# A change to a kernel

A Trainium2 kernel in raw Bass. Each change is traced through the code before it is run; then its result is given, and at the end why.

## The inputs

From the reference program:

~~~python
D_MODEL = 2048
BATCH = 1
SEQ = 256
DEPTH = 1
CHUNK = 64
N_MEM = 256
POOL_WINDOWS = (2, 4, 8, 16)
POOL_GROUPS = len(POOL_WINDOWS)
POOL_WIDTH = D_MODEL
POOL_GROUP_DIM = POOL_WIDTH // POOL_GROUPS
SSD_EXPAND = 2
SSD_INNER = SSD_EXPAND * D_MODEL
SSD_HEAD_DIM = 64
SSD_HEADS = SSD_INNER // SSD_HEAD_DIM
SSD_GROUPS = 8
SSD_STATE = 128
SSD_CONV = 4
SSD_CONV_DIM = SSD_INNER + 2 * SSD_GROUPS * SSD_STATE
N_BRANCH = 2
IN_COLS = POOL_WIDTH + SSD_INNER + SSD_CONV_DIM + SSD_HEADS + N_BRANCH * D_MODEL
X_HEADS = 4
X_HEAD_DIM = 128
X_WIDTH = X_HEADS * X_HEAD_DIM
D_FF = 5632
EPS = 1e-6
kernel_name = "hybrid_pool_ssd_macaron_sandwich_block"
~~~

The reference program's inputs, by name, type and shape:

~~~text
x: float32 [1, 256, 2048]
mem: float32 [1, 256, 2048]
ffn1_pre_g: float32 [1, 2048]
ffn1_w1: float32 [1, 2048, 5632]
ffn1_w3: float32 [1, 2048, 5632]
ffn1_w2: float32 [1, 5632, 2048]
ffn1_post_g: float32 [1, 2048]
mix_pre_g: float32 [1, 2048]
w_in: float32 [1, 2048, 16448]
b_gate: float32 [1, 4096]
pool_w: float32 [1, 4, 512, 512]
pool_scale: float32 [1, 2048]
w_pool_out: float32 [1, 2048, 2048]
conv_w: float32 [1, 4, 6144]
conv_b: float32 [1, 6144]
dt_bias: float32 [1, 64]
a_log: float32 [1, 64]
d_skip: float32 [1, 64]
ssd_norm_g: float32 [1, 4096]
w_ssd_out: float32 [1, 4096, 2048]
w_mix_out: float32 [1, 2048, 2048]
mix_post_g: float32 [1, 2048]
xattn_pre_g: float32 [1, 2048]
mem_norm_g: float32 [1, 2048]
w_q: float32 [1, 2048, 512]
w_k: float32 [1, 2048, 512]
w_v: float32 [1, 2048, 512]
w_xo: float32 [1, 512, 2048]
xattn_post_g: float32 [1, 2048]
ffn2_pre_g: float32 [1, 2048]
ffn2_w1: float32 [1, 2048, 5632]
ffn2_w3: float32 [1, 2048, 5632]
ffn2_w2: float32 [1, 5632, 2048]
ffn2_post_g: float32 [1, 2048]
~~~

## The kernel

This version passes the check below. Parts that the changes do not touch are left out, as marked.

~~~python
from contextlib import ExitStack
import concourse.bass as bass
from concourse import mybir
ALU = mybir.AluOpType
ACT = mybir.ActivationFunctionType
F32 = mybir.dt.float32
F32R = mybir.dt.float32r
BF16 = mybir.dt.bfloat16
AX = mybir.AxisListType
P = 128
RING = 4
AHEAD = 3
CK = 2
NCOL = 512
# ... lines 15 to 21 left out
def hybrid_block(nc, x, mem, ffn1_pre_g, ffn1_w1, ffn1_w3, ffn1_w2, ffn1_post_g, mix_pre_g, w_in, b_gate,
# ... lines 23 to 26 left out
    _, S, D = x.shape
    DFF = ffn1_w1.shape[2]
    INNER = w_ssd_out.shape[1]
    CONV = conv_w.shape[2]
    HEADS = dt_bias.shape[1]
    GROUPS = (CONV - INNER) // 2 // P
    HPG = HEADS // GROUPS
    T = S // P
    KD = D // P
    M = NCOL // P
    NJ = D // NCOL
    NP = DFF // NCOL
    CD = KD // CK
    CF = DFF // P // CK
    CI = INNER // P // CK
# ... lines 42 to 83 left out
    def first(name):
        return jobs[name][1]
# ... lines 86 to 92 left out
    def row_count(name):
        return 1 + [n for n in row_users if slot(n) == slot(name)].index(name)
    areas = {0: [], 1: []}
    for q in range(4):
        areas[q % 2].append(("pre0", q))
    areas[0] += [("hidden", 0, NP - 1)]
    for q in range(4):
        areas[q % 2].append(("pre1", q))
# ... lines 101 to 108 stand in the diff
    areas[1] += ["score1", "probT1"]
    for q in range(4):
        areas[q % 2].append(("pre3", q))
    areas[0] += [("hidden", 1, NP - 1)]
    def use(k, name):
        return areas[k].index(name) + 1
    split_kinds = ("pre0", "pre1", "pre2", "pre3", "hidden", "merged", "mem")
    splits = {k: [n for n in areas[k] if isinstance(n, tuple) and n[0] in split_kinds] for k in (0, 1)}
    def high_use(k, name):
        return sum(1 if n[0] in ("hidden", "merged") else 2 for n in splits[k][:splits[k].index(name) + 1])
    with ExitStack() as ctx:
        def at(name, kb, shape, dt=F32):
            return nc.alloc_sbuf_tensor_at(name, shape, dt, offset=BASE + int(kb * KB))
# ... lines 122 to 124 left out
        res = at("res", 48, [P, T, D])
        uh = at("uh", 64, [P, KD, S], F32R)
        ul = at("ul", 80, [P, KD, S], F32R)
        hidh = at("hidh", 96, [P, DFF // P, S], F32R)
# ... lines 129 to 135 stand in the diff
        mixl = at("mixl", 112, [P, KD, S], F32R)
        poolh = at("poolh", 128, [P, M, S], F32R)
        pooll = at("pooll", 132, [P, M, S], F32R)
# ... lines 139 to 145 left out
        yn = at("yn", 96, [P, INNER // P, S])
# ... lines 147 to 152 left out
        csb = at("csb", 152, [P, HPG, T, P])
        xc = at("xc", 160, [P, M, S])
        X = at("X", 164, [P, T, NCOL])
# ... lines 156 to 161 stand in the diff
        dtw = at("dtw", 184, [P, 8, HEADS])
        DTR, AB, EX, LG = 0, 2, 4, 6
        cst = at("cst", 168, [P, P])
# ... lines 165 to 169 left out
        ynh = at("ynh", 128, [P, INNER // P, S], F32R)
        ynl = at("ynl", 96, [P, INNER // P, S], F32R)
        sig_b = at("sig_b", 160, [P, T, D])
        memh = at("memh", 96, [P, KD, S], F32R)
# ... lines 174 to 179 stand in the diff
        prob = at("prob", 156, [P, T, X_HEADS, S])
        probT = at("probT", 164, [P, T, X_HEADS, S])
        oh = at("oh", 172, [P, M, S], F32R)
# ... lines 183 to 188 left out
        cols = at("cols", 205.5, [P, 368])
# ... lines 190 to 198 left out
        G_COL = {"pre0": 0, "pre1": KD, "pre2": 2 * KD, "pre3": 3 * KD, "mem": 4 * KD}
        PS_COL, NG_COL, CW_COL, CB_COL = 5 * KD, 6 * KD, 8 * KD, 8 * KD + 192
        J = ctx.enter_context(nc.psum_tensor("J", [P, 2, T, NCOL], F32))
        A = ctx.enter_context(nc.psum_tensor("A", [P, 2, T, NCOL], F32))
# ... lines 203 to 206 left out
        def area(k):
            return A[:, k].rearrange("p t (a n) -> p (t a) n", n=S)
        cs_dram = nc.dram_tensor("cs_dram", [T, HEADS, P], F32).ap()
        def sem(name):
            return ctx.enter_context(nc.semaphore(name))
# ... lines 212 to 218 left out
        t_ready = [sem("t_ready0"), sem("t_ready1")]
        t_high = [sem("t_high0"), sem("t_high1")]
        t_moved = [sem("t_moved0"), sem("t_moved1")]
# ... lines 222 to 230 left out
        turned_ready = sem("turned_ready")
        hid_loaded = sem("hid_loaded")
# ... lines 233 to 257 left out
        gated = sem("gated")
        y_squares = sem("y_squares")
# ... lines 260 to 266 stand in the diff
        max_ready = sem("max_ready")
        probs = sem("probs")
# ... lines 269 to 273 left out
        o_high = sem("o_high")
        o_low = sem("o_low")
# ... lines 276 to 288 stand in the diff
            return before + name[-1]
        HALVES = {("down", 0, NJ - 1): 3, "v": 1, ("xo", NJ - 1): CX, ("down", 1, NJ - 1): 3}
        def half(name):
            return list(HALVES).index(name) + 1
        def panel(w, k, col):
            return w[k * CK * P:(k + 1) * CK * P, col].rearrange("(k p) n -> p k n", p=P)
        C1 = D + INNER
# ... lines 296 to 299 left out
        def _(sp):
            sp.dma_start(ident[:], identity).then_inc(ident_loaded, 16)
            chunk = [0]
            def load(src, i=None, per=0, view=None, top=False):
                c = chunk[0]
                r = c % RING
                if i is not None or c >= RING:
                    sp.wait_ge(low, lin(c - RING + 1, i, per))
                if top and i is not None:
                    sp.sem_inc(panels, 1)
                dst = raw[:, r] if view is None else view(r)
                sp.dma_start(dst, src).then_inc(loaded[r], 16)
# ... lines 312 to 378 left out
            for n in range(2 * T):
                t, c = n // 2, slice(n % 2 * D // 2, (n % 2 + 1) * D // 2)
# ... lines 381 to 384 left out
        def _(pool):
            def load_row(name, src, i=None):
# ... lines 387 to 399 stand in the diff
                        load_row(("down", f, o), g[0:1, bass.ds(i * (2 * NCOL) + o * NCOL, NCOL)], i)
            for n, g in enumerate((mix_pre_g, xattn_pre_g, ffn2_pre_g, mem_norm_g, pool_scale)):
                pool.dma_start(rows[(n + 1) * KD:(n + 2) * KD, 0, :], g[0].rearrange("(b p) -> b p", p=P)).then_inc(rows_loaded, 16)
            pool.dma_start(rows[6 * KD:8 * KD, 0, :], ssd_norm_g[0].rearrange("(b p) -> b p", p=P)).then_inc(rows_loaded, 16)
# ... lines 404 to 415 left out
            pool.wait_ge(t_moved[1], use(1, "csT"))
# ... lines 417 to 419 left out
            def load_csb(g):
                for t in range(T):
                    pool.dma_start(csb[:, :, t, :], cs_dram[t:t + 1, bass.ds(g * HPG, HPG), :].to_broadcast([P, HPG, P])).then_inc(csb_loaded, 16)
# ... lines 423 to 436 stand in the diff
            move_turned(1)
            down_rows(1, ffn2_post_g)
        @block.tensor
        def _(pe):
            chunk = [0]
            def take(i=None, per=0):
                c = chunk[0]
                pe.wait_ge(high, lin(c + 1, i, per))
                pe.wait_ge(low, lin(c + 1, i, per))
                chunk[0] += 1
                return c % RING
            def claim(name, i=None, per=1):
                n = number(name)
                if n >= 2:
                    pe.wait_ge(evacuated[n % 2], lin(n // 2, i, per))
            def token_chunks(name, xh, xl, ks, last_k, i=None, per=0, before=None):
                o = tok(slot(name))
                for k in ks:
                    if before is not None:
                        before(k)
                    r = take(i, per)
                    for kk in range(CK):
                        for t in range(T):
                            a, b = xh[:, k * CK + kk, t * P:(t + 1) * P], xl[:, k * CK + kk, t * P:(t + 1) * P]
                            nc.tensor.matmul(o[:, t], b, wh[:, r, kk], start=(k == 0 and kk == 0), stop=False)
                            nc.tensor.matmul(o[:, t], a, wh[:, r, kk], start=False, stop=False)
                            mm = nc.tensor.matmul(o[:, t], a, wl[:, r, kk], start=False,
                                                  stop=(k == last_k and kk == CK - 1))
                    mm.then_inc(used, 1)
# ... lines 466 to 495 left out
            def claim_area(k, name, i=None, per=1):
                n = use(k, name) - 1
                if n >= 1:
                    pe.wait_ge(t_moved[k], lin(n, i, per))
            def turn(k, src):
                o = area(k)
                for m in range(M):
                    for t in range(T):
                        tr = nc.tensor.transpose(o[:, m, t * P:(t + 1) * P], src[:, t, m * P:(m + 1) * P], ident[:])
                tr.then_inc(t_ready[k], 1)
# ... lines 506 to 513 left out
            def turn_halves(n, qs):
                for t in range(T):
                    for q in qs:
# ... lines 517 to 519 left out
                        for m in range(M):
                            c = slice(q * NCOL + m * P, q * NCOL + (m + 1) * P)
                            tr = nc.tensor.transpose(area(q % 2)[:, m, t * P:(t + 1) * P], res[:, t, c], ident[:])
# ... lines 523 to 530 left out
            def turn_rows():
                pe.wait_ge(rows_loaded, 16 * 9)
                widths = (P, 96, 96, 48)
                for n, wd in enumerate(widths):
                    tr = nc.tensor.transpose(J[:, 1, 0, sum(widths[:n]):sum(widths[:n + 1])], rows[0:wd, n, :], ident[0:wd, 0:wd])
                tr.then_inc(cols_ready, 1)
            def ffn(f):
                def turn_hidden():
                    pe.wait_ge(evacuated[slot(("up", f, 0))], moved(("up", f, NP - 1)))
                    claim_area(0, ("hidden", f, NP - 1))
                    turn(0, hid)
# ... lines 542 to 585 left out
            feature_chunks("pin0", uh, ul, range(0, 2), CD - 1, before=pre_wait(1))
            turn_halves(1, (2, 3))
            feature_chunks("pin0", uh, ul, range(2, 7), CD - 1, before=pre_wait(1))
            pe.wait_ge(normed, 2)
            claim_area(0, "rbc")
            nc.tensor.matmul(A[:, 0, 0, 0:S], ones[:], diag[:].rearrange("p t n -> p (t n)"), start=True, stop=True).then_inc(t_ready[0], 1)
            feature_chunks("pin0", uh, ul, range(7, CD), CD - 1, before=pre_wait(1))
# ... lines 593 to 609 left out
            for t in range(T):
                tr = nc.tensor.transpose(A[:, 1, 0, t * HEADS:(t + 1) * HEADS], dt_rows[:, t * P:(t + 1) * P], ident[0:HEADS, 0:HEADS])
            tr.then_inc(t_ready[1], 1)
# ... lines 613 to 618 left out
            nc.tensor.matmul(A[:, 1, 1, 0:HEADS], upper[:], small[:, AV], start=True, stop=True).then_inc(t_ready[1], 1)
            feature_chunks("pin1", uh, ul, range(7, CD), CD - 1)
            claim_area(1, "csT")
            nc.tensor.transpose(A[:, 1, 0, 0:P], small[:, CS:CS + T].rearrange("p t h -> p (t h)"), ident[:]).then_inc(t_ready[1], 1)
# ... lines 623 to 636 left out
            def cb(half, pair):
# ... lines 638 to 643 left out
                mm.then_inc(t_ready[1], 1)
            claim("B1")
            feature_chunks("B1", uh, ul, range(0, 5), CD - 1)
            cb(0, 0)
            feature_chunks("B1", uh, ul, range(5, 6), CD - 1)
# ... lines 649 to 658 stand in the diff
                claim(("x", 0), i)
                if i is None:
                    feature_chunks(("x", 0), uh, ul, range(0, 5), CD - 1, i, per)
                    cb(1, 0)
                    feature_chunks(("x", 0), uh, ul, range(5, 6), CD - 1, i, per)
# ... lines 664 to 675 stand in the diff
                tr.then_inc(t_ready[0], 1)
                token_chunks(("z", 0), uh, ul, range(5, CD), CD - 1, i, per)
                pe.wait_ge(w_ready, lin(1, i, 1))
                pe.wait_ge(xdt_ready, lin(1, i, 1))
                claim_area(1, ("Y", 0), i)
# ... lines 681 to 685 left out
                mm.then_inc(t_ready[1], 1)
            group()
            with pe.Fori(1, GROUPS) as g:
                group(g)
# ... lines 690 to 699 stand in the diff
                claim_area(0, ("merged", j))
# ... lines 701 to 726 stand in the diff
            feature_chunks("k", memh, meml, range(7, CD), CD - 1)
            claim("q")
            feature_chunks("q", uh, ul, range(0, 2), CD - 1, before=pre_wait(2))
            turn_res(2, (2, 3))
            feature_chunks("q", uh, ul, range(2, CD), CD - 1, before=pre_wait(2))
            claim("v")
            token_chunks("v", memh, meml, range(0, 1), CD - 1)
            pe.wait_ge(evacuated[slot("k")], moved("k"))
            pe.wait_ge(evacuated[slot("q")], moved("q"))
            for t in range(T):
# ... lines 737 to 739 left out
                mm.then_inc(t_ready[t], 1)
            token_chunks("v", memh, meml, range(1, 7), CD - 1)
            pe.wait_ge(probs_scaled, T)
            for mt in range(T):
                claim_area(mt, f"probT{mt}")
                for h in range(X_HEADS):
                    for t in range(T):
                        tr = nc.tensor.transpose(area(mt)[:, h, t * P:(t + 1) * P], prob[:, t, h, mt * P:(mt + 1) * P], ident[:])
                tr.then_inc(t_ready[mt], 1)
            last_by_half("v", memh, meml, CD)
            claim("attend")
            for mt in range(T):
                pe.wait_ge(t_moved[mt], use(mt, f"probT{mt}"))
# ... lines 753 to 772 left out
        def _(act):
            at_chunk = [0]
            act.dma_start(rows[0:KD, 0, :], ffn1_pre_g[0].rearrange("(b p) -> b p", p=P)).then_inc(first_row_loaded, 16)
            def advance(i=None, per=0):
                c = at_chunk[0] + AHEAD
                at_chunk[0] += 1
                if c < NCH:
                    r = c % RING
                    act.wait_ge(loaded[r], lin(16 * (c // RING + 1), i, 16 * per // RING))
                    if i is not None or c >= RING:
                        act.wait_ge(used, lin(c - RING + 1, i, per))
                    nc.scalar.activation(wh[:, r], raw[:, r], ACT.Copy).then_inc(high, 1)
            def to(n, i=None, per=0):
                assert at_chunk[0] <= n, (at_chunk[0], n)
                while at_chunk[0] < n:
                    advance(i, per)
            def done(i=None, per=0):
                act.wait_ge(used, lin(at_chunk[0], i, per))
            def first_split(r):
                act.wait_ge(loaded[r], 16)
                nc.scalar.activation(wh[:, r], raw[:, r], ACT.Copy).then_inc(high, 1)
# ... lines 794 to 822 left out
            def split_area(k, name, gain, dst):
                act.wait_ge(t_ready[k], use(k, name))
                for m in range(M):
                    a = nc.scalar.activation(dst[:, m], area(k)[:, m], ACT.Copy, scale=cols[:, gain + m:gain + m + 1])
                    if m % 2 == 1:
                        a.then_inc(t_high[k], 1)
# ... lines 829 to 905 left out
            act.wait_ge(t_moved[1], use(1, "dt"))
            nc.scalar.activation(dtw[:, EX:EX + T], dtw[:, DTR:DTR + T], ACT.Abs).then_inc(dt_func, 1)
            act.wait_ge(dt_func, 2)
            nc.scalar.activation(dtw[:, EX:EX + T], dtw[:, EX:EX + T], ACT.Exp, scale=-1.0).then_inc(dt_func, 1)
# ... lines 910 to 912 left out
            def pool_high(g):
# ... lines 914 to 916 left out
                nc.scalar.activation(poolh[:], win_a[:], ACT.Copy).then_inc(pooled_high, 1)
# ... lines 918 to 935 left out
            def conv_silu(name, dst, n, i=None, per=0):
                act.wait_ge(conv_done, lin(CONVS.index(name) + 1, i, 1))
                nc.scalar.activation(dst, dst, ACT.Silu).then_inc(n, 1)
# ... lines 939 to 954 left out
            def finish_square(g0, i=None):
                act.wait_ge(gated, lin(g0 + 1, i, 1))
                for t in range(T):
                    sq = nc.scalar.activation(zs[:, t], yb[:, t], ACT.Square, accum_out=ssq_res[:, t:t + 1])
                sq.then_inc(y_squares, 1)
            def finish_z(g0, i=None):
# ... lines 961 to 979 stand in the diff
                at_chunk[0] = c0
                per = 2 * CD
                if i is not None:
                    finish_z(0, i - 1)
                to(c0 + 2, i, per)
                if i is not None:
                    finish_square(0, i - 1)
                to(c0 + 3, i, per)
                if i is not None:
                    root(g_root + 1, i - 1)
# ... lines 990 to 1005 stand in the diff
                to(c0 + 2 * CD, i, per)
            group()
            with act.Fori(1, GROUPS) as g:
                group(g)
            c0 = first(("gate_b", 0))
            at_chunk[0] = c0
            finish_z(GROUPS - 1)
            to(c0 + 2)
            finish_square(GROUPS - 1)
# ... lines 1015 to 1025 stand in the diff
                nc.scalar.activation(sig_b[:, :, j * NCOL:(j + 1) * NCOL], sig_b[:, :, j * NCOL:(j + 1) * NCOL],
                                     ACT.Sigmoid).then_inc(gate_ready, 1)
                if j < NJ - 1:
                    for b in range(3 * j, min(3 * j + 3, GROUPS)):
                        to(end(("gate_b", j)) + 2 + b - 3 * j)
# ... lines 1031 to 1039 stand in the diff
                if t >= 1:
                    act.wait_ge(mem_squares, t)
                nc.scalar.activation(mem_junk[:], memx[:, t], ACT.Square, accum_out=ssq_res[:, t:t + 1]).then_inc(mem_squares, 1)
                to(at_chunk[0] + 1)
            next_root()
            for j in range(NJ):
# ... lines 1046 to 1055 stand in the diff
            pre_high(2, 1)
            to(end("k"))
            done()
            nc.scalar.activation(kT[:], feat(slot("k")), ACT.Copy).then_inc(evacuated[slot("k")], 1)
# ... lines 1060 to 1068 left out
            nc.scalar.activation(qT[:], feat(slot("q")), ACT.Copy).then_inc(evacuated[slot("q")], 1)
# ... lines 1070 to 1079 left out
            for mt in range(T):
                act.wait_ge(t_ready[mt], use(mt, f"probT{mt}"))
                nc.scalar.activation(probT[:, mt], area(mt), ACT.Copy).then_inc(t_moved[mt], 1)
            to(end("v"))
            act.wait_ge(half_done, half("v"))
            nc.scalar.activation(V[:, 0], tok(slot("v"))[:, 0], ACT.Copy).then_inc(v_moved, 1)
            done()
            nc.scalar.activation(V[:, 1], tok(slot("v"))[:, 1], ACT.Copy).then_inc(v_moved, 1)
            act.wait_ge(v_moved, T)
            act.sem_inc(evacuated[slot("v")], 1)
            for b in range(2):
                act.wait_ge(attended, b + 1)
                nc.scalar.activation(oh[:, 2 * b:2 * b + 2], feat(slot("attend"))[:, 2 * b:2 * b + 2], ACT.Copy).then_inc(o_high, 1)
# ... lines 1093 to 1105 left out
        def _(dve):
# ... lines 1107 to 1109 left out
            def link(ins):
                steps[0] += 1
                ins.then_inc(step, 1)
                dve.wait_ge(step, lin(steps[0], *loop))
            def advance(i=None, per=0):
                c = at_chunk[0] + AHEAD
                at_chunk[0] += 1
                if c < NCH:
                    r = c % RING
                    dve.wait_ge(high, lin(c + 1, i, per))
                    nc.vector.tensor_tensor(wl[:, r], raw[:, r], wh[:, r].bitcast(F32), ALU.subtract).then_inc(low, 1)
            def to(n, i=None, per=0):
                assert at_chunk[0] <= n, (at_chunk[0], n)
                while at_chunk[0] < n:
                    advance(i, per)
            def done(i=None, per=0):
# ... lines 1126 to 1165 left out
            def post_halves(n, name, factor, between=lambda q: None):
# ... lines 1167 to 1169 left out
                for t in range(T):
                    ap = slice(t, t + 1)
                    dve.wait_ge(half_squares, T * HALF_NORMS.index(n) + t + 1)
                    link(nc.vector.tensor_reduce(ssum[:, ap], ssq_job[:, t], AX.X, ALU.add))
                    nc.vector.tensor_scalar(sv[:, ap], ssum[:, ap], f / D, f * EPS, ALU.mult, ALU.add).then_inc(var_ready, 1)
# ... lines 1175 to 1195 left out
            def low_area(k, name, gain, hi, dst):
                for m in range(M):
                    if m % 2 == 0:
                        dve.wait_ge(t_high[k], high_use(k, name) - 1 + m // 2)
                    l = nc.vector.scalar_tensor_tensor(out=dst[:, m], in0=area(k)[:, m], scalar=cols[:, gain + m:gain + m + 1],
                                                       in1=hi[:, m].bitcast(F32), op0=ALU.mult, op1=ALU.subtract)
                l.then_inc(t_moved[k], 1)
            def pre_low(n, q):
                low_area(q % 2, (f"pre{n}", q), G_COL[f"pre{n}"] + q * M, uh[:, q * M:(q + 1) * M], ul[:, q * M:(q + 1) * M])
            def pre_root(n):
                dve.wait_ge(res_squares, squares_before(n) + T)
                roots[0] += 1
                nc.vector.tensor_scalar(sv, ssq_res, 1.0 / D, EPS, ALU.mult, ALU.add).then_inc(var_ready, 1)
                dve.wait_ge(root_ready, roots[0])
            def pre_norm_behind(n, first_splits=lambda r: None):
# ... lines 1211 to 1219 left out
                if n == 0:
                    dve.wait_ge(cols_ready, 3)
                    nc.vector.tensor_copy(cols[:, KD:], J[:, 1, 0, KD:368]).then_inc(cols_ready, 1)
                advance()
                pre_root(n)
                if n != 1:
                    nc.vector.reciprocal(sr_u, ss).then_inc(normed, 1)
                else:
                    link(nc.vector.reciprocal(sr_u, ss))
# ... lines 1229 to 1242 stand in the diff
                        h, l = (in_blocks(x[:, bass.ds(i * M, M), t * P:(t + 1) * P]) for x in (hidh, hidl))
                        o = nc.vector.tensor_tensor(l, hraw_blocks(t), h.bitcast(F32), ALU.subtract)
                    o.then_inc(hid_low, 1)
                def last_low():
                    dve.wait_ge(t_high[0], high_use(0, ("hidden", f, NP - 1)))
                    sl = slice((NP - 1) * M, NP * M)
                    nc.vector.tensor_tensor(hidl[:, sl], area(0), hidh[:, sl].bitcast(F32), ALU.subtract).then_inc(t_moved[0], 1)
                def pair(i=None):
# ... lines 1251 to 1253 left out
                    if i is not None:
                        hidden_low(i - 1)
                    to(c0 + 2 * CD, i, 2 * CD)
                    done(i, 2 * CD)
                    dve.wait_ge(evacuated[slot(g)], lin(moved(g), i, 1))
                    for t in range(T):
                        h = nc.vector.scalar_tensor_tensor(out=hid[:, t], in0=tok(slot(u))[:, t], scalar=sr_u[:, t:t + 1],
# ... lines 1261 to 1270 stand in the diff
                to(d0 + 2)
                last_low()
# ... lines 1273 to 1276 left out
            nc.vector.tensor_copy(cols[:, 0:KD], J[:, 0, 0, 0:KD]).then_inc(cols_ready, 1)
# ... lines 1278 to 1282 left out
            def pool_window(g):
                done()
                nc.vector.tensor_tensor(pool_x[:], feat(slot(f"pin{g}")), rbc[:].unsqueeze(1).to_broadcast([P, M, S]),
                                        ALU.mult).then_inc(evacuated[slot(f"pin{g}")], 1)
# ... lines 1287 to 1290 left out
                src = pool_x
                for n in range(g + 1):
                    dst = (win_a, win_b)[n % 2]
# ... lines 1294 to 1296 left out
                    src = dst
# ... lines 1298 to 1300 left out
                nc.vector.tensor_tensor(win_a[:], win_b[:], pool_x[:], ALU.subtract).then_inc(pooled_ready, 1)
            def pool_low(g):
                dve.wait_ge(pooled_high, g + 1)
                nc.vector.tensor_tensor(pooll[:], win_a[:], poolh[:].bitcast(F32), ALU.subtract).then_inc(pooled_low, 1)
# ... lines 1305 to 1313 left out
            def conv_in(name, i=None, per=0):
                done(i, per)
                o = bc_in if i is None and isinstance(name, str) else x_in
                nc.vector.tensor_tensor(o[:], feat(slot(name)), rbc[:].unsqueeze(1).to_broadcast([P, M, S]),
                                        ALU.mult).then_inc(evacuated[slot(name)], 1)
                dve.wait_ge(evacuated[slot(name)], lin(moved(name), i, 1))
# ... lines 1320 to 1398 left out
            with dve.Fori(0, NJ) as j:
# ... lines 1400 to 1410 left out
                dve.sem_inc(evacuated[slot(("gate_a", 0))], 1)
# ... lines 1412 to 1414 left out
                nc.vector.tensor_tensor(F[:, :, bass.ds(j * NCOL, NCOL)], tok(slot(("pool_out", 0))), sig_a[:],
                                        ALU.mult).then_inc(merged, 1)
                dve.wait_ge(merged, j + 1)
                dve.sem_inc(evacuated[slot(("pool_out", 0))], 1)
# ... lines 1419 to 1423 left out
            def cb_masked(half, pair):
                dve.wait_ge(t_ready[1], use(1, ("cb", 2 * half + pair)))
# ... lines 1426 to 1430 left out
                l.then_inc(t_moved[1], 1)
# ... lines 1432 to 1440 left out
            def finish_gate(g0, i=None):
                dve.wait_ge(t_ready[1], lin(use(1, ("Y", g0)), i, 1))
                nc.vector.tensor_tensor(yb[:], A[:, 1], yb[:], ALU.add).then_inc(t_moved[1], 1)
                dve.wait_ge(t_moved[1], lin(use(1, ("Y", g0)), i, 1))
                dve.wait_ge(evacuated[slot(("z", 0))], lin(moved(("z", g0)), i, 1))
                nc.vector.tensor_tensor(yb[:], yb[:], zs[:], ALU.mult).then_inc(gated, 1)
            def finish_var(g0, i=None):
                dve.wait_ge(y_squares, lin(g0 + 1, i, 1))
                nc.vector.tensor_scalar(sv, ssq_res, 1.0 / WG, EPS, ALU.mult, ALU.add).then_inc(var_ready, 1)
            def finish_scale(g0, i=None):
                dve.wait_ge(root_ready, lin(g_root + g0 + 1, i, 1))
                link(nc.vector.reciprocal(sr, ss))
# ... lines 1453 to 1458 stand in the diff
            step0 = steps[0]
            def group(i=None):
# ... lines 1461 to 1463 left out
                steps[0] = step0 if i is None else step0 + FIRST_STEPS
                loop[0], loop[1] = i, GROUP_STEPS
                if i is None:
                    dve.wait_ge(used, c0)
                    dve.wait_ge(t_moved[1], use(1, ("cb", 1)))
# ... lines 1469 to 1483 left out
                if i is None:
                    dve.wait_ge(t_moved[1], use(1, ("cb", 3)))
                dve.wait_ge(csb_loaded, lin(16 * T, i, 16 * T))
                for h in range(HPG):
# ... lines 1488 to 1492 left out
                    if i is None and h == HPG // 2 - 1:
# ... lines 1494 to 1497 left out
                to(c0 + CD + 4, i, per)
                dve.wait_ge(exp_ready, lin(1, i, 1))
# ... lines 1500 to 1506 stand in the diff
                link(nc.vector.tensor_tensor(heads(yb[:]), heads(X[:]),
                                             d_bc[:, dt_sl].unsqueeze(1).unsqueeze(3).to_broadcast([P, T, HPG, HEAD_DIM]), ALU.mult))
# ... lines 1509 to 1511 left out
            with dve.Fori(1, GROUPS) as g:
# ... lines 1513 to 1517 left out
            c0 = first(("gate_b", 0))
            at_chunk[0] = c0
            to(c0 + 1)
            finish_gate(GROUPS - 1)
            to(c0 + 3)
            finish_var(GROUPS - 1)
            to(c0 + 4)
# ... lines 1525 to 1532 stand in the diff
                done()
                row_wait(name)
                for t in range(T):
                    b = nc.vector.scalar_tensor_tensor(out=sig_b[:, t, j * NCOL:(j + 1) * NCOL], in0=tok(slot(name))[:, t],
                                                       scalar=sr_u[:, t:t + 1], in1=row_bc[:, slot(name)], op0=ALU.mult, op1=ALU.add)
                b.then_inc(gate_biased, 1)
                dve.wait_ge(gate_biased, NJ + j + 1)
                dve.sem_inc(evacuated[slot(name)], 1)
                if j < NJ - 1:
# ... lines 1542 to 1547 stand in the diff
                                        ALU.subtract).then_inc(t_moved[0], 1)
# ... lines 1549 to 1556 stand in the diff
                sg = sig_b[:, :, j * NCOL:(j + 1) * NCOL]
                Fj = F[:, :, j * NCOL:(j + 1) * NCOL]
# ... lines 1559 to 1564 stand in the diff
            dve.wait_ge(mem_squares, T)
# ... lines 1566 to 1577 stand in the diff
            pre_low(2, 1)
            to(end("k") + 2)
            pre_low(2, 2)
# ... lines 1581 to 1584 left out
            nc.vector.tensor_scalar(sr_q, sr_u, float(P) ** -0.5, None, ALU.mult).then_inc(normed, 1)
            to(first("v") + 1)
            dve.wait_ge(normed, 3)
            for t in range(T):
                n = slice(t * X_HEADS, (t + 1) * X_HEADS)
                dve.wait_ge(t_ready[t], use(t, f"score{t}"))
                link(nc.vector.tensor_reduce(smax[:, 0, n], area(t), AX.X, ALU.max))
                nc.vector.tensor_scalar(smax[:, 1, n], smax[:, 0, n], sr_q[:, t:t + 1], -1.0, ALU.mult, ALU.mult).then_inc(max_ready, 1)
            for t in range(T):
# ... lines 1594 to 1597 left out
                dve.sem_inc(t_moved[t], 1)
                link(nc.vector.reciprocal(smax[:, 3, n], smax[:, 2, n]))
                nc.vector.tensor_tensor(prob[:, t], prob[:, t], smax[:, 3, n].unsqueeze(2).to_broadcast([P, X_HEADS, S]),
                                        ALU.mult).then_inc(probs_scaled, 1)
# ... lines 1602 to 1642 left out
~~~

## The check

Each version is built for the chip and then run in the instruction-level simulator with its race detector on. The run must end, and the outputs must be finite and agree with the reference within bounds. A version can fail by a data race, a semaphore race, a deadlock, NaN or inf, wrong values, a read of memory that it has not written, or a refusal by the build. The simulator fills memory that was never written with NaN and refuses most reads of bytes that still belong to an earlier tile.

## Change 1, to the kernel above

~~~diff
--- before.py
+++ after.py
@@ -101,8 +101,8 @@
     areas[0] += ["rbc"]
     areas[1] += ["dt", "cs", "csT", ("cb", 0), ("cb", 1), ("cb", 2), ("cb", 3)] + [("Y", g) for g in range(GROUPS)]
     for g in range(GROUPS):
-        areas[0] += [("xT", g), ("yT", g)]
-    areas[0] += [("merged", j) for j in range(NJ)] + [("mem", q) for q in range(4)]
+        areas[0] += [("xT", g)]
+    areas[0] += [("merged", NJ - 1)]
     for q in range(4):
         areas[q % 2].append(("pre2", q))
     areas[0] += ["score0", "probT0"]
@@ -129,7 +129,7 @@
         hidl = at("hidl", 140, [P, DFF // P, S], F32R)
         silu_g = at("silu_g", 184, [P, T, NCOL])
         hid = at("hid", 188, [P, T, NCOL])
-        turned = at("turned", 192, [P, NCOL // 32, T, 32])
+        turned = at("turned", 192, [P, M, M, T, 32])
         hraw = at("hraw", 196, [P, M, S])
         F = at("F", 184, [P, T, D])
         mixh = at("mixh", 96, [P, KD, S], F32R)
@@ -156,6 +156,9 @@
         Xdt = at("Xdt", 168, [P, T, NCOL])
         zs = at("zs", 172, [P, T, NCOL])
         yb = at("yb", 176, [P, T, NCOL])
+        y_turn = at("y_turn", 172, [P, M, M, T, 32])
+        m_turn = at("m_turn", 176, [P, M, M, T, 32])
+        m_raw = at("m_raw", 180, [P, M, S])
         rbc = at("rbc", 180, [P, S])
         small = at("small", 181, [P, 8, HEADS])
         DTV, AV, CS, REM, EA = 0, 2, 4, 6, 7
@@ -174,6 +177,8 @@
         meml = at("meml", 112, [P, KD, S], F32R)
         memx = at("memx", 128, [P, T, D])
         mem_junk = at("mem_junk", 176, [P, D], BF16)
+        mem_turn = at("mem_turn", 144, [P, 4, M, M, T, 32])
+        mem_raw = at("mem_raw", 160, [P, KD, S])
         kT = at("kT", 144, [P, M, S])
         V = at("V", 148, [P, T, NCOL])
         qT = at("qT", 152, [P, M, S])
@@ -260,7 +265,17 @@
         y_normed = sem("y_normed")
         yn_high = sem("yn_high")
         yn_low = sem("yn_low")
+        y_turned = sem("y_turned")
+        y_loaded = sem("y_loaded")
         merged = sem("merged")
+        m_turned = sem("m_turned")
+        m_loaded = sem("m_loaded")
+        m_high = sem("m_high")
+        m_low = sem("m_low")
+        mem_turned = sem("mem_turned")
+        mem_moved = sem("mem_moved")
+        mem_high = sem("mem_high")
+        mem_low = sem("mem_low")
         mem_loaded = sem("mem_loaded")
         mem_squares = sem("mem_squares")
         mem_normed = sem("mem_normed")
@@ -276,13 +291,20 @@
         stored = sem("stored")
         def lin(static, i, per):
             return static if i is None else i * per + static
+        def natural(x):
+            return x.rearrange("p (t a n) -> p t a n", t=T, n=32)
+        def turned_order(x):
+            return x.rearrange("p (a t n) -> p t a n", t=T, n=32)
+        MEM_MARKS = {0: ((1, 6, 0),), 1: ((2, 2, 1), (2, 5, 2)), 2: ((3, 1, 3),)}
         CONVS = ["B0", "C0", "B1", "C1", ("x", 0)]
         def turned_before(f):
             return f * (NP - 1)
         def in_blocks(x):
             return x.rearrange("p k (a n) -> p k a n", n=32)
+        def by_block(x, t):
+            return x.rearrange("p k (a t n) -> p k t a n", t=T, n=32)[:, :, t]
         def hraw_blocks(t):
-            return hraw[:].rearrange("p k (a t n) -> p k t a n", t=T, n=32)[:, :, t]
+            return by_block(hraw[:], t)
         def squares_of(name):
             stage = ("down", 0) if name[:2] == ("down", 0) else ("down", 1) if name[:2] == ("down", 1) else name[0]
             before = {("down", 0): 0, "mix_out": NJ - 1, "xo": 2 * NJ - 1, ("down", 1): 3 * NJ - 2}[stage]
@@ -387,13 +409,21 @@
                 s = slot(name)
                 pool.wait_ge(evacuated[s], lin(number(name) // 2, i, 1))
                 pool.dma_start(row_bc[:, s], src.to_broadcast([P, NCOL])).then_inc(row_loaded[s], 16)
+            def move_block(dst, src, done):
+                for c in range(M):
+                    for a in range(P // 32):
+                        pool.dma_start(dst[32 * c:32 * (c + 1), :, a * 64:(a + 1) * 64],
+                                       src[32 * a:32 * (a + 1), c].rearrange("p k t n -> p k (t n)")).then_inc(done, 16)
+            def move_y(g):
+                pool.wait_ge(y_turned, g + 1)
+                for c in range(M):
+                    for a in range(P // 32):
+                        pool.dma_start(yn[32 * c:32 * (c + 1), g * M:(g + 1) * M].rearrange("p k (t a n) -> p (k t) a n", t=T, n=32)[:, :, a],
+                                       y_turn[32 * a:32 * (a + 1), c].rearrange("p k t n -> p (k t) n")).then_inc(y_loaded, 16)
             def move_turned(f):
                 for j in range(NP - 1):
                     pool.wait_ge(turned_ready, turned_before(f) + j + 1)
-                    for c in range(M):
-                        for a in range(P // 32):
-                            pool.dma_start(hraw[32 * c:32 * (c + 1), :, a * 64:(a + 1) * 64],
-                                           turned[32 * a:32 * (a + 1), c::4].rearrange("p b t n -> p b (t n)")).then_inc(hid_loaded, 16)
+                    move_block(hraw, turned, hid_loaded)
             def down_rows(f, g):
                 with pool.Fori(0, NJ // 2) as i:
                     for o in range(2):
@@ -423,14 +453,27 @@
             load_csb(0)
             with pool.Fori(0, NJ) as j:
                 load_row(("gate_a", 0), b_gate[0:1, bass.ds(j * NCOL, NCOL)], j)
-            with pool.Fori(1, GROUPS) as g:
+            pool.sem_inc(y_loaded, 1)
+            for g in range(1, GROUPS):
                 pool.wait_ge(seg_ready, g)
                 load_csb(g)
-            for j in range(NJ):
+                move_y(g - 1)
+            for j in range(2):
                 load_row(("gate_b", j), b_gate[0:1, D + j * NCOL:D + (j + 1) * NCOL])
+            move_y(GROUPS - 1)
+            for j in range(2, NJ):
+                load_row(("gate_b", j), b_gate[0:1, D + j * NCOL:D + (j + 1) * NCOL])
+            for j in range(NJ - 1):
+                pool.wait_ge(m_turned, j + 1)
+                move_block(m_raw, m_turn, m_loaded)
             pool.wait_ge(used, end(("ssd_out", NJ - 1)))
             pool.dma_start(memx[:], mem[0].rearrange("(t p) d -> p t d", p=P)).then_inc(mem_loaded, 16)
-            for j in range(NJ):
+            for j in range(2):
+                load_row(("mix_out", j), mix_post_g[0:1, j * NCOL:(j + 1) * NCOL])
+            for q in range(4):
+                pool.wait_ge(mem_turned, q + 1)
+                move_block(mem_raw[:, q * M:(q + 1) * M], mem_turn[:, q], mem_moved)
+            for j in range(2, NJ):
                 load_row(("mix_out", j), mix_post_g[0:1, j * NCOL:(j + 1) * NCOL])
             for j in range(NJ):
                 load_row(("xo", j), xattn_post_g[0:1, j * NCOL:(j + 1) * NCOL])
@@ -649,10 +692,6 @@
             cb(0, 1)
             feature_chunks("B1", uh, ul, range(6, CD), CD - 1)
             feature_job("C1")
-            def turn_y(g0, i=None):
-                pe.wait_ge(y_normed, lin(g0 + 1, i, 1))
-                claim_area(0, ("yT", g0), i, 2)
-                turn(0, yb)
             def group(i=None):
                 chunk[0] = first(("x", 0))
                 per = 2 * CD
@@ -664,12 +703,11 @@
                     cb(1, 1)
                 else:
                     feature_chunks(("x", 0), uh, ul, range(0, 6), CD - 1, i, per)
-                    turn_y(0, i - 1)
                 feature_chunks(("x", 0), uh, ul, range(6, CD), CD - 1, i, per)
                 claim(("z", 0), i)
                 token_chunks(("z", 0), uh, ul, range(0, 5), CD - 1, i, per)
                 pe.wait_ge(xc_silu, lin(1, i, 1))
-                claim_area(0, ("xT", 0), i, 2)
+                claim_area(0, ("xT", 0), i, 1)
                 for t in range(T):
                     for m in range(M):
                         tr = nc.tensor.transpose(A[:, 0, t, m * P:(m + 1) * P], xc[:, m, t * P:(t + 1) * P], ident[:])
@@ -690,10 +728,7 @@
             chunk[0] = first(("gate_b", 0))
             for j in range(NJ):
                 claim(("gate_b", j))
-                token_chunks(("gate_b", j), uh, ul, range(0, 6), CD - 1)
-                if j == 0:
-                    turn_y(GROUPS - 1)
-                token_chunks(("gate_b", j), uh, ul, range(6, CD), CD - 1)
+                token_chunks(("gate_b", j), uh, ul, range(CD), CD - 1)
             pe.wait_ge(yn_low, GROUPS)
             def turn_merged(j):
                 pe.wait_ge(merged, NJ + j + 1)
@@ -701,26 +736,18 @@
                 turn(0, F[:, :, j * NCOL:(j + 1) * NCOL])
             for j in range(NJ):
                 claim(("ssd_out", j))
-                token_chunks(("ssd_out", j), ynh, ynl, range(0, 3), CI - 1)
-                if j >= 1:
-                    turn_merged(j - 1)
-                token_chunks(("ssd_out", j), ynh, ynl, range(3, CI), CI - 1)
+                token_chunks(("ssd_out", j), ynh, ynl, range(CI), CI - 1)
             for j in range(NJ):
                 claim(("mix_out", j))
                 if j == 0:
-                    pe.wait_ge(t_moved[0], use(0, ("merged", NJ - 2)))
+                    pe.wait_ge(m_low, NJ - 1)
                 for k in range(CD):
                     if j == 0 and k == 3:
                         turn_merged(NJ - 1)
                     if j == 0 and k == CD - 2:
                         pe.wait_ge(t_moved[0], use(0, ("merged", NJ - 1)))
-                    if (j, k) in ((1, 3), (1, 6), (2, 1), (2, 4)):
-                        q = ((1, 3), (1, 6), (2, 1), (2, 4)).index((j, k))
-                        pe.wait_ge(mem_normed, T)
-                        claim_area(0, ("mem", q))
-                        turn(0, memx[:, :, q * NCOL:(q + 1) * NCOL])
                     token_chunks(("mix_out", j), uh, ul, range(k, k + 1), CD - 1)
-            pe.wait_ge(t_moved[0], use(0, ("mem", 3)))
+            pe.wait_ge(mem_low, 4)
             claim("k")
             feature_chunks("k", memh, meml, range(0, 7), CD - 1)
             turn_res(2, (0, 1))
@@ -961,19 +988,10 @@
                 act.wait_ge(used, lin(end(("z", g0)), i, 2 * CD))
                 if i is not None or g0 >= 1:
                     act.wait_ge(root_ready, lin(g_root + g0, i, 1))
+                    act.wait_ge(y_loaded, lin(1 + 256 * g0, i, 256))
                 for t in range(T):
                     a = nc.scalar.activation(zs[:, t], tok(slot(("z", 0)))[:, t], ACT.Silu, scale=sr_u[:, t:t + 1])
                 a.then_inc(evacuated[slot(("z", 0))], 1)
-            def finish_y(g0, i=None):
-                act.wait_ge(t_ready[0], lin(use(0, ("yT", g0)), i, 2))
-                for m in range(M):
-                    if i is None:
-                        dst, sc = yn[:, g0 * M + m], cols[:, NG_COL + g0 * M + m:NG_COL + g0 * M + m + 1]
-                    else:
-                        dst = yn[:, bass.ds(i * M + (g0 * M + m), 1)].rearrange("p a n -> p (a n)")
-                        sc = cols[:, bass.ds(i * M + (NG_COL + g0 * M + m), 1)]
-                    a = nc.scalar.activation(dst, area(0)[:, m], ACT.Copy, scale=sc)
-                a.then_inc(t_moved[0], 1)
             g_root = roots[0]
             def group(i=None):
                 c0 = first(("x", 0))
@@ -990,16 +1008,13 @@
                 else:
                     to(c0 + 4)
                     conv_silu("C1", cT[:], bc_silu)
-                to(c0 + 7, i, per)
-                if i is not None:
-                    finish_y(0, i - 1)
                 to(c0 + CD, i, per)
                 act.wait_ge(seg_ready, lin(1, i, 1))
                 nc.scalar.activation(E[:], E[:], ACT.Exp).then_inc(exp_ready, 1)
                 to(c0 + CD + 4, i, per)
                 conv_silu(("x", 0), xc[:], xc_silu, i)
                 to(c0 + CD + 6, i, per)
-                act.wait_ge(t_ready[0], lin(use(0, ("xT", 0)), i, 2))
+                act.wait_ge(t_ready[0], lin(use(0, ("xT", 0)), i, 1))
                 if i is not None:
                     act.wait_ge(gated, i)
                 nc.scalar.activation(X[:], A[:, 0], ACT.Copy).then_inc(t_moved[0], 1)
@@ -1015,11 +1030,11 @@
             to(c0 + 3)
             roots[0] = g_root + GROUPS
             root(roots[0])
-            to(c0 + 7)
-            finish_y(GROUPS - 1)
             def yn_split(b):
-                act.wait_ge(t_moved[0], use(0, ("yT", GROUPS - 1)))
-                nc.scalar.activation(ynh[:, b * M:(b + 1) * M], yn[:, b * M:(b + 1) * M], ACT.Copy).then_inc(yn_high, 1)
+                act.wait_ge(y_loaded, 1 + 256 * GROUPS)
+                for k in range(b * M, (b + 1) * M):
+                    a = nc.scalar.activation(ynh[:, k], yn[:, k], ACT.Copy, scale=cols[:, NG_COL + k:NG_COL + k + 1])
+                a.then_inc(yn_high, 1)
             for j in range(NJ):
                 to(end(("gate_b", j)) + 1)
                 act.wait_ge(gate_biased, NJ + j + 1)
@@ -1031,9 +1046,16 @@
                         yn_split(b)
             for j in range(NJ):
                 nxt = first(("ssd_out", j + 1)) if j < NJ - 1 else first(("mix_out", 0))
-                to(nxt + 3)
-                act.wait_ge(t_ready[0], use(0, ("merged", j)))
-                nc.scalar.activation(uh[:, j * M:(j + 1) * M], area(0), ACT.Copy).then_inc(t_high[0], 1)
+                if j < NJ - 1:
+                    to(nxt + 8)
+                    act.wait_ge(m_loaded, 256 * (j + 1))
+                    for t in range(T):
+                        a = nc.scalar.activation(in_blocks(uh[:, j * M:(j + 1) * M, t * P:(t + 1) * P]), by_block(m_raw[:], t), ACT.Copy)
+                    a.then_inc(m_high, 1)
+                else:
+                    to(nxt + 3)
+                    act.wait_ge(t_ready[0], use(0, ("merged", j)))
+                    nc.scalar.activation(uh[:, j * M:(j + 1) * M], area(0), ACT.Copy).then_inc(t_high[0], 1)
             to(first(("mix_out", 0)) + 4)
             act.wait_ge(mem_loaded, 16)
             for t in range(T):
@@ -1046,10 +1068,13 @@
                 to(end(("mix_out", j)))
                 done()
                 job_square(("mix_out", j), squares_of(("mix_out", j)), col=slice(j, j + 1))
-                marks = {0: ((1, 3, 0), (1, 6, 1)), 1: ((2, 1, 2), (2, 4, 3))}.get(j, ())
-                for jj, k, q in marks:
+                for jj, k, q in MEM_MARKS.get(j, ()):
                     to(first(("mix_out", jj)) + k)
-                    split_area(0, ("mem", q), G_COL["mem"] + q * M, memh[:, q * M:(q + 1) * M])
+                    act.wait_ge(mem_moved, 256 * (q + 1))
+                    for m in range(q * M, (q + 1) * M):
+                        c = G_COL["mem"] + m
+                        a = nc.scalar.activation(natural(memh[:, m]), turned_order(mem_raw[:, m]), ACT.Copy, scale=cols[:, c:c + 1])
+                    a.then_inc(mem_high, 1)
             next_root()
             to(first("k") + 7)
             pre_high(2, 0)
@@ -1229,14 +1254,16 @@
                     for t in range(T):
                         d = nc.vector.tensor_scalar(diag[:, t], ident[:], sr_u[:, t:t + 1], None, ALU.mult)
                     d.then_inc(normed, 1)
+            def turn_blocks(dst, src, done):
+                for t in range(T):
+                    tr = nc.vector.transpose(dst.rearrange("p c k t n -> p t k c n")[:, t], src[:, t].rearrange("p (k c n) -> p k c n", k=M, n=32))
+                tr.then_inc(done, 1)
             def ffn(f):
                 c0 = first(("gate", f, 0))
                 g, u = ("gate", f, 0), ("up", f, 0)
-                def turn_blocks(i=None):
+                def turn_hidden(i=None):
                     dve.wait_ge(evacuated[slot(u)], lin(moved(u), i, 1))
-                    for t in range(T):
-                        tr = nc.vector.transpose(turned[:, :, t], hid[:, t].rearrange("p (b n) -> p b n", n=32))
-                    tr.then_inc(turned_ready, 1)
+                    turn_blocks(turned, hid, turned_ready)
                 def hidden_low(i):
                     dve.wait_ge(hid_high, lin(turned_before(f) + 1, i, 1))
                     for t in range(T):
@@ -1261,10 +1288,10 @@
                                                            in1=silu_g[:, t], op0=ALU.mult, op1=ALU.mult)
                     h.then_inc(evacuated[slot(u)], 1)
                 pair()
-                turn_blocks()
+                turn_hidden()
                 with dve.Fori(1, NP - 1) as j:
                     pair(j)
-                    turn_blocks(j)
+                    turn_hidden(j)
                 pair(NP - 1)
                 d0 = first(("down", f, 0))
                 at_chunk[0] = d0
@@ -1453,6 +1480,8 @@
                 for t in range(T):
                     l = nc.vector.tensor_scalar(yb[:, t], yb[:, t], sr[:, t:t + 1], None, ALU.mult)
                 l.then_inc(y_normed, 1)
+                dve.wait_ge(y_normed, lin(g0 + 1, i, 1))
+                turn_blocks(y_turn, yb, y_turned)
             g_root = roots[0]
             GROUP_STEPS = 5
             FIRST_STEPS = 2
@@ -1500,7 +1529,7 @@
                 c = cbm[:, 0:1] if i is None else cbm[:, bass.ds(i, 1)]
                 nc.vector.tensor_tensor(E[:], E[:], c.to_broadcast([P, HPG, 3 * P]), ALU.mult).then_inc(w_ready, 1)
                 to(c0 + CD + 6, i, per)
-                dve.wait_ge(t_moved[0], lin(use(0, ("xT", 0)), i, 2))
+                dve.wait_ge(t_moved[0], lin(use(0, ("xT", 0)), i, 1))
                 dt_sl = slice(0, HPG) if i is None else bass.ds(i * HPG, HPG)
                 nc.vector.tensor_tensor(heads(Xdt[:]), heads(X[:]), small[:, DTV:DTV + T, dt_sl].unsqueeze(3).to_broadcast([P, T, HPG, HEAD_DIM]),
                                         ALU.mult).then_inc(xdt_ready, 1)
@@ -1525,8 +1554,10 @@
             finish_scale(GROUPS - 1)
             def yn_split(b):
                 dve.wait_ge(yn_high, b + 1)
-                nc.vector.tensor_tensor(ynl[:, b * M:(b + 1) * M], yn[:, b * M:(b + 1) * M],
-                                        ynh[:, b * M:(b + 1) * M].bitcast(F32), ALU.subtract).then_inc(yn_low, 1)
+                for k in range(b * M, (b + 1) * M):
+                    l = nc.vector.scalar_tensor_tensor(out=ynl[:, k], in0=yn[:, k], scalar=cols[:, NG_COL + k:NG_COL + k + 1],
+                                                       in1=ynh[:, k].bitcast(F32), op0=ALU.mult, op1=ALU.subtract)
+                l.then_inc(yn_low, 1)
             for j in range(NJ):
                 name = ("gate_b", j)
                 to(end(name))
@@ -1542,6 +1573,12 @@
                     for b in range(3 * j, min(3 * j + 3, GROUPS)):
                         to(end(name) + 2 + b - 3 * j)
                         yn_split(b)
+            def merged_moved_low(j):
+                dve.wait_ge(m_high, j + 1)
+                for t in range(T):
+                    h, l = (in_blocks(x[:, j * M:(j + 1) * M, t * P:(t + 1) * P]) for x in (uh, ul))
+                    o = nc.vector.tensor_tensor(l, by_block(m_raw[:], t), h.bitcast(F32), ALU.subtract)
+                o.then_inc(m_low, 1)
             def merged_low(j):
                 dve.wait_ge(t_high[0], high_use(0, ("merged", j)))
                 nc.vector.tensor_tensor(ul[:, j * M:(j + 1) * M], area(0), uh[:, j * M:(j + 1) * M].bitcast(F32),
@@ -1549,8 +1586,8 @@
             for j in range(NJ):
                 name = ("ssd_out", j)
                 if j >= 1:
-                    to(first(name) + 3)
-                    merged_low(j - 1)
+                    to(first(name) + 8)
+                    merged_moved_low(j - 1)
                 to(end(name))
                 done()
                 dve.wait_ge(gate_ready, NJ + j + 1)
@@ -1559,6 +1596,9 @@
                 nc.vector.tensor_tensor(sg, tok(slot(name)), sg, ALU.mult).then_inc(evacuated[slot(name)], 1)
                 dve.wait_ge(evacuated[slot(name)], moved(name))
                 nc.vector.tensor_tensor(Fj, Fj, sg, ALU.add).then_inc(merged, 1)
+                if j < NJ - 1:
+                    dve.wait_ge(merged, NJ + j + 1)
+                    turn_blocks(m_turn, Fj, m_turned)
             to(first(("mix_out", 0)) + 3)
             merged_low(NJ - 1)
             to(first(("mix_out", 0)) + 6)
@@ -1566,12 +1606,22 @@
             inv_root(ssq_res, D)
             for t in range(T):
                 nc.vector.tensor_scalar(memx[:, t], memx[:, t], sr[:, t:t + 1], None, ALU.mult).then_inc(mem_normed, 1)
+            dve.wait_ge(mem_normed, T)
+            for q in range(4):
+                turn_blocks(mem_turn[:, q], memx[:, :, q * NCOL:(q + 1) * NCOL], mem_turned)
+                if q % 2 == 1:
+                    advance()
             for j in range(NJ):
                 to(end(("mix_out", j)))
                 gained(("mix_out", j), squares_of(("mix_out", j)) + 1, col=slice(j * NCOL, (j + 1) * NCOL), last=1.0 if j == NJ - 1 else None)
-                for jj, k, q in {0: ((1, 3, 0), (1, 6, 1)), 1: ((2, 1, 2), (2, 4, 3))}.get(j, ()):
+                for jj, k, q in MEM_MARKS.get(j, ()):
                     to(first(("mix_out", jj)) + k)
-                    low_area(0, ("mem", q), G_COL["mem"] + q * M, memh[:, q * M:(q + 1) * M], meml[:, q * M:(q + 1) * M])
+                    dve.wait_ge(mem_high, q + 1)
+                    for m in range(q * M, (q + 1) * M):
+                        c = G_COL["mem"] + m
+                        l = nc.vector.scalar_tensor_tensor(out=natural(meml[:, m]), in0=turned_order(mem_raw[:, m]), scalar=cols[:, c:c + 1],
+                                                           in1=natural(memh[:, m].bitcast(F32)), op0=ALU.mult, op1=ALU.subtract)
+                    l.then_inc(mem_low, 1)
             post_norm(2, ("mix_out", NJ - 1), pause=advance)
             to(first("k") + 7)
             pre_low(2, 0)
~~~

### Trace

1. The diff, in order.
- `areas[0]` loses every `yT`, `mem` and all but one `merged`; the use counts on t_ready[0], t_moved[0] and t_high[0] follow.
- `turned` becomes [P, M, M, T, 32]. y_turn (172), m_turn (176), m_raw (180), mem_turn (144) and mem_raw (160) are new SBUF areas.
- New semaphores: y_turned, y_loaded, m_turned/m_loaded/m_high/m_low, mem_turned/mem_moved/mem_high/mem_low.
- Layout helpers and MEM_MARKS are added.
- Pool gets move_block and move_y; the group loop is unrolled and the moves go in among the row loads.
- PE loses turn_y, all but the last of the merged turns and the mem turns, and gains waits on m_low and mem_low.
- ACT drops finish_y, scales in yn_split, and reads m_raw and mem_raw.
- DVE gets turn_blocks, y_turn, merged_moved_low, the mem turns and the matching lows.

2. Area counts. `areas[0]` now holds one `xT` per group, so `lin(use(0, ("xT", 0)), i, 1)` advances by one. PE, ACT and DVE all changed 2 to 1. The claim for group 1 waits for one use more than group 0's, and ACT's X copy is still the one t_moved[0] increment per use. The list then ends with one `merged` (one t_high, as high_use counts) before pre2. These counts agree.

3. Is the transposed layout right? The VectorE transpose works in 32×32 blocks. Token 32a+n, feature k*128+32c+i lands at partition 32a+i, index [c, k, t, n]. move_block copies partitions 32a.. at [c] to partitions 32c.., columns a*64 + t*32 + n. `by_block` reads (a t n), so token t*128+32a+n at partition 32c+i of block k is correct. move_y writes (t a n) directly: `(k t)` has step 128 and merges, giving [32, 8, 32] on both sides. For mem, `turned_order` reads (a t n) and `natural` writes (t a n), both viewed as t a n. Values agree. Partitions stay in dim 0 on both DMA sides.

4. Space. Each small area is 4*4*2*32*4 = 4096 B; mem_turn is 16 KiB (144 to 160), mem_raw 16 KiB (160 to 176), m_raw 4 KiB (180 to 184, against F at 184). All lie below existing areas, so the total does not grow.

5. y_turn shares bytes with zs. Can ACT write zs while the DMAs still read y_turn? finish_z(0, i-1) waits `lin(1 + 256*g0, i, 256)`. At group i=1 the wait is 1, met by `pool.sem_inc(y_loaded, 1)`. At i=4 it is 769, moves 0 to 2. The tail call with g0=7 waits 1793, moves 0 to 6. In the other direction, turn_blocks writes y_turn after finish_gate, whose read of zs precedes it through gated, y_squares (ACT's junk write into zs) and the root. Closed.

6. Can another increment meet a y_loaded wait? move_y(g) waits y_turned g+1. DVE's turn g follows evacuated z of g, which ACT raised after waiting 1+256*g. So move g is issued only after all of moves 0 to g-1 have landed. Every threshold sits at a point with nothing later in flight; the wait at 1 also precedes move 0. Closed.

7. yn. The gain moved from finish_y to yn_split: ACT scales into ynh, and DVE computes yn*gain − ynh into ynl. yn and ynl share offset 96, and each k is read and written at the same index, after ACT's yn_high. `1 + 256 * GROUPS` = 2049 covers all moves. Pool issues move_y(7) after only gate_b rows 0 and 1, whose slots are freed by ACT's and DVE's earlier evacuations, so no cycle appears.

8. The merged path. m_turn is rewritten by turn j+1; m_raw is rewritten by move j+1. DVE at ssd_out j+1 first runs merged_moved_low(j), which waits m_high j+1; ACT raised that after `m_loaded` reached 256*(j+1). Only then is m_turned j+2 raised. For j=0, 1, 2 the values are 256, 512, 768, each with no later move in flight. mem_junk at 176 is written by ACT after it has seen 768, so m_turn is free. PE waits m_low 3 before mix_out. Sound.

9. Now mem. `turn_blocks(mem_turn[:, q], ...)` runs for q=0..3 on DVE, with only `advance()` after q=1 and q=3. Each turn has its own bytes, so DVE waits for no move. mem_turned climbs to 4 without regard to mem_moved. Pool does `pool.wait_ge(mem_turned, q + 1)` and then issues 16 DMAs on mem_moved, with no wait for its own previous batch.

10. What does ACT wait for? `act.wait_ge(mem_moved, 256 * (q + 1))`, first 256 for q=0 before reading mem_raw[:, 0:4]. Pool may by then have issued batches 1, 2 and 3 too, with batch 0 64 DMAs totalling 1024. The question is whether only batch 0 can bring the count to 256. The Trainium skill's page "DMA: Bandwidth & Descriptors" says completion is not FIFO per issuing engine, that the 16 SDMA engines finish independently, and that two DMAs in flight on one semaphore can let a wait pass before the earlier one has landed. With early engine completions of batch 1 counted in, 256 can be reached while part of batch 0 is still missing.

11. Is there another ordering that closes it? ACT's earlier waits on mem's own semaphores are mem_loaded and mem_squares, both before the turns. Pool's next waits are mem_turned, already free to reach 4. The waits at 256, 512 and 768 are all open this way; only 1024 is exact. By contrast, SP's weight loads keep `loaded[r]` per ring slot and the rows keep `row_loaded[s]` per slot, so those concurrent transfers do not share a count.

12. Remaining mem points. mem_turn covers ynh's upper half; memx's load waits `used` at the end of ssd_out, and DVE is behind mem_squares. mem_raw covers sig_b, whose last read by DVE precedes mem_turned. kT, V and qT are written after PE's wait on mem_low 4, behind 1024. Pool loads mix_out rows 0 and 1 first, so DVE's `gained` is not starved. These hold.

13. The y and merged hand-offs hold because each move is gated behind the one before. The mem moves are not: three waits on mem_moved can be met by increments of different, unordered DMAs, and the data read behind them is then not ordered either. The wait itself is faulty before the read of mem_raw is reached, so a semaphore race is the forecast. The residue is that the checker might order one queue's DMAs, in which case nothing else found here fails.

Verdict before the run: it fails with a semaphore race (chance of passing: 27 in 100).

### Result

The version was refused by the build.

~~~text
AssertionError: scalar_tensor_tensor: in0 lowers to [[4096, 128], [32, 2], [64, 4], [1, 32]], which has 3 free dimensions of more than one element; the compiler back end takes at most two besides the partition dimension (contiguous dimensions merge: slice or rearrange the operand so that they do, or issue one scalar_tensor_tensor per outer index) (the compiler back end: "ScalarTensorTensor instruction requires 2D or 3D inputs")
  line 1690, in kernel: hybrid_block(nc, *args)
  line 1130, in hybrid_block: @block.vector
  line 1622, in _: l = nc.vector.scalar_tensor_tensor(out=natural(meml[:, m]), in0=turned_order(mem_raw[:, m]), scalar=cols[:, c:c + 1],
~~~

## Trying a fix

The assertion names `in0` of DVE's mem low part. `turned_order(mem_raw[:, m])` gives free dimensions [32, 2], [64, 4], [1, 32] for t, a and n: token t*128 + 32a + n lies at a*64 + t*32 + n, so none merge. `scalar_tensor_tensor` takes two. Change 1 added this line. A repair must issue one instruction per t, leaving [64, 4], [1, 32]; `memh` and `meml` stay in natural order for PE. The yn low part reads contiguous `yn[:, k]`, so it needs no split. The build stopped before any race check, so steps 9 to 11 still stand: batches of 256 on `mem_moved` overlap, and increments of a later batch can fill the waits at 256, 512 and 768. Pool must wait for each batch before issuing the next.

~~~diff
--- before.py
+++ after.py
@@ -474,4 +474,5 @@
                 pool.wait_ge(mem_turned, q + 1)
                 move_block(mem_raw[:, q * M:(q + 1) * M], mem_turn[:, q], mem_moved)
+                pool.wait_ge(mem_moved, 256 * (q + 1))
             for j in range(2, NJ):
                 load_row(("mix_out", j), mix_post_g[0:1, j * NCOL:(j + 1) * NCOL])
@@ -1620,6 +1621,8 @@
                     for m in range(q * M, (q + 1) * M):
                         c = G_COL["mem"] + m
-                        l = nc.vector.scalar_tensor_tensor(out=natural(meml[:, m]), in0=turned_order(mem_raw[:, m]), scalar=cols[:, c:c + 1],
-                                                           in1=natural(memh[:, m].bitcast(F32)), op0=ALU.mult, op1=ALU.subtract)
+                        for t in range(T):
+                            l = nc.vector.scalar_tensor_tensor(out=natural(meml[:, m])[:, t], in0=turned_order(mem_raw[:, m])[:, t],
+                                                               scalar=cols[:, c:c + 1], in1=natural(memh[:, m].bitcast(F32))[:, t],
+                                                               op0=ALU.mult, op1=ALU.subtract)
                     l.then_inc(mem_low, 1)
             post_norm(2, ("mix_out", NJ - 1), pause=advance)
~~~

Each `scalar_tensor_tensor` now has at most two free dimensions, and the last one still raises `mem_low` once per q, so PE's count of 4 holds. Pool's wait orders every later increment of `mem_moved` behind the 256 already counted; it depends only on DMAs already issued, so it adds no cycle. The risk is a fault elsewhere that the refusal hid, such as in the y or merged hand-offs or on a left-out line. That risk is moderate. Chance of passing: 77 in 100.

The patched version stopped with an error in the simulator.

~~~text
RuntimeError: Attempt to update semaphore #163 y_loaded in software dma but it must start at 0 and instead its value is 1
~~~

### A second try, on top of the first

The first fault is gone: the version builds, and the run now meets a fault that the refusal hid. Pool runs `pool.sem_inc(y_loaded, 1)` before the group loop, so `y_loaded` holds 1 when the first DMA of `move_y(0)` is to update it, and a software DMA's semaphore must start at 0. Step 5 used that 1 to meet ACT's first wait, 1 + 256*0, and step 7 counted it in 2049. Change 1 added the line. Merely dropping it leaves thresholds that are one too high. A repair must keep `y_loaded` for DMAs alone and still give ACT a nonzero count in the loop. Pool can wait for 256*(g + 1) and then raise a separate `y_moved`, which starts with the extra 1. `m_loaded` and `mem_moved` get no such increment.

~~~diff
--- before.py
+++ after.py
@@ -268,4 +268,5 @@
         y_turned = sem("y_turned")
         y_loaded = sem("y_loaded")
+        y_moved = sem("y_moved")
         merged = sem("merged")
         m_turned = sem("m_turned")
@@ -421,4 +422,6 @@
                         pool.dma_start(yn[32 * c:32 * (c + 1), g * M:(g + 1) * M].rearrange("p k (t a n) -> p (k t) a n", t=T, n=32)[:, :, a],
                                        y_turn[32 * a:32 * (a + 1), c].rearrange("p k t n -> p (k t) n")).then_inc(y_loaded, 16)
+                pool.wait_ge(y_loaded, 256 * (g + 1))
+                pool.sem_inc(y_moved, 1)
             def move_turned(f):
                 for j in range(NP - 1):
@@ -454,5 +457,5 @@
             with pool.Fori(0, NJ) as j:
                 load_row(("gate_a", 0), b_gate[0:1, bass.ds(j * NCOL, NCOL)], j)
-            pool.sem_inc(y_loaded, 1)
+            pool.sem_inc(y_moved, 1)
             for g in range(1, GROUPS):
                 pool.wait_ge(seg_ready, g)
@@ -990,5 +993,5 @@
                 if i is not None or g0 >= 1:
                     act.wait_ge(root_ready, lin(g_root + g0, i, 1))
-                    act.wait_ge(y_loaded, lin(1 + 256 * g0, i, 256))
+                    act.wait_ge(y_moved, lin(1 + g0, i, 1))
                 for t in range(T):
                     a = nc.scalar.activation(zs[:, t], tok(slot(("z", 0)))[:, t], ACT.Silu, scale=sr_u[:, t:t + 1])
@@ -1033,5 +1036,5 @@
             root(roots[0])
             def yn_split(b):
-                act.wait_ge(y_loaded, 1 + 256 * GROUPS)
+                act.wait_ge(y_moved, 1 + GROUPS)
                 for k in range(b * M, (b + 1) * M):
                     a = nc.scalar.activation(ynh[:, k], yn[:, k], ACT.Copy, scale=cols[:, NG_COL + k:NG_COL + k + 1])
~~~

`y_loaded` is now updated by DMAs only and starts at 0. Pool's increments of `y_moved` follow one another in program order: ACT needs 1 for group 0 and 8 for group 7, and `yn_split` needs 9. Each increment after the first stands behind a full batch of 256. Pool waits only for DMAs it has issued, so no cycle is added. One more semaphore is used. The risk is a later fault in the merged or mem path, which this run may not have reached. Chance of passing: 77 in 100.

The patched version passed the check.

The run confirms that the build takes the per-`t` form and that `y_loaded`, now raised by DMAs alone, starts at 0; the patched version was not run on a chip. The patch cures both reported faults. Pool's wait inside the mem loop was not tested alone. It gives up the overlap of the four mem batches, and its last pass also holds `mix_out` rows 2 and 3 behind batch 3. The second patch orders more as well: each `move_y` now holds Pool's next loads until its batch has landed. The tries say "must" too strongly. A `move_block` that writes token order, as `move_y` does, would also keep `in0` to one run, and a semaphore for each mem batch would also keep the counts apart. No run shows that ACT's first wait needed a nonzero count.

## Why change 1 failed

The limit on `scalar_tensor_tensor` is the build's own: besides the partition dimension, at most two dimensions that do not merge. Before the change `low_area` served the mem stage. It read `area(k)[:, m]`, which PE's transposes had filled in token order, so each operand was one run of 256. The same tensor in the order that `move_block` leaves does not collapse, while `natural` alone does.

The second rule concerns a semaphore that a DMA raises. The Trainium skill's page "DMA: Bandwidth & Descriptors" asks that it be dedicated and be 0 at its first DMA use, and the simulator enforces this for software DMAs. Before the change no such semaphore existed on the y path: PE turned `yb` through `area(0)`, and the `yT` counts of compute instructions carried the order.

On a chip. The build refuses this version, so no program exists and nothing reaches a chip.

The trace in hindsight. Step 3 took the `natural` and `turned_order` views for values only: "Values agree." Step 12 then closed the mem stage with "These hold". Neither asked whether the instruction accepts the operand's shape. The `in_blocks` form, kept in `merged_moved_low`, gives no cover: it passes k, a, n views to `tensor_tensor`, another instruction. The printed `scalar_tensor_tensor` calls of the passing kernel take plain slices per `m` or per `t`.

Steps 5 and 6 called `y_loaded` closed on ordering alone. They missed that a software DMA's semaphore must start at 0, while `pool.sem_inc(y_loaded, 1)` runs before the first DMA on it; the first patched version was stopped by exactly that. Step 13 repeated the error for the y path with "The y and merged hand-offs hold", and its forecast of a semaphore race was not the result. The patched version keeps engine increments on `y_moved`.

Steps 9 to 11 found a different weakness, the shared count on `mem_moved`. It agrees with the rule for waits on DMA increments: one that a wait did not count is safe only when ordered after the wait or after the increments counted, and those batches had neither order. No run tested it, since the build refused the version first and the first patch already made Pool wait after each batch.

To carry over. When a change feeds a rearranged view to `scalar_tensor_tensor`, write each operand as step and count pairs, merge contiguous neighbours, and check that at most two free dimensions remain. When it adds a semaphore for software DMAs, check that nothing else raises it, above all before the first DMA does.
